# A change to a kernel

A Trainium2 kernel in raw Bass. Each change is traced through the code before it is run; then its result is given, and at the end why.

## The inputs

From the reference program:

~~~python
D_MODEL = 1024
BATCH = 1
SEQ = 1024
DEPTH = 1
N_MIXERS = 2
EPS = 1e-6
GDN_QK_HEADS = 8
GDN_V_HEADS = 16
GDN_HEAD_DIM = 128
GDN_CONV = 4
GDN_CHUNK = 64
GDN_QK_W = GDN_QK_HEADS * GDN_HEAD_DIM
GDN_V_W = GDN_V_HEADS * GDN_HEAD_DIM
GDN_CONV_W = 2 * GDN_QK_W + GDN_V_W
GDN_IN = GDN_CONV_W + GDN_V_W + 2 * GDN_V_HEADS
NSA_HEADS = 16
NSA_GROUPS = 4
NSA_HPG = NSA_HEADS // NSA_GROUPS
NSA_HEAD_DIM = 64
NSA_CMP_LEN = 32
NSA_CMP_STRIDE = 16
NSA_SLC_LEN = 64
NSA_TOP_K = 8
NSA_WINDOW = 512
NSA_QBLOCK = 128
NSA_Q_W = NSA_HEADS * NSA_HEAD_DIM
NSA_KV_W = NSA_GROUPS * NSA_HEAD_DIM
NSA_IN = 2 * NSA_Q_W + 6 * NSA_KV_W + 3 * NSA_HEADS
REL_BUCKETS = 32
REL_MAX_DIST = 128
NEG_INF = -1e30
N_HEADS_A = 4
HEAD_DIM_A = 64
W_A = N_HEADS_A * 2 * HEAD_DIM_A
N_HEADS_B = 4
HEAD_DIM_B = D_MODEL // 8
W_B = N_HEADS_B * HEAD_DIM_B
CONV_W = 4
Q_BLOCK = 128
MLSTM_CHUNK = 64
N_IN = 4 * W_A + 5 * W_B + 2 * N_HEADS_B + 2 * D_MODEL
_drawn_inputs = setup_inputs
def setup_inputs(seed=0):
    out = dict(first_inputs(seed))
    for name, value in second_inputs(seed + 1).items():
        if name != "x":
            out[name + "_2"] = value
    return out
def setup_inputs(seed=0):
    import zlib
    import numpy as np
    out = dict(_drawn_inputs(seed))
    spreads = {}
    factors = {'ada_b': 3.06}
    for name, (base, spread) in spreads.items():
        noise = np.random.default_rng([zlib.crc32(name.encode()), seed]).standard_normal(out[name].shape)
        drawn = base * np.exp(spread * noise) if base else spread * noise
        out[name] = jnp.asarray(drawn.astype(out[name].dtype))
    for name, factor in factors.items():
        out[name] = (out[name] * factor).astype(out[name].dtype)
    return out
~~~

## The kernel

This version passes the check below. Parts that the changes do not touch are left out, as marked.

~~~python
from contextlib import ExitStack
import numpy as np
import concourse.bass as bass
from concourse import mybir
F32 = mybir.dt.float32
F32R = mybir.dt.float32r
ALU = mybir.AluOpType
ACT = mybir.ActivationFunctionType
AX = mybir.AxisListType.X
P = 128
D = 1024
T = 1024
KD = D // P
NT = T // P
HALF = 512
# ... lines 16 to 33 left out
def stage_norm(nc, ctx, io, keep):
    own = ExitStack()
    with own:
        def sb(name, shape, dt=F32):
            return own.enter_context(nc.sbuf_tensor(name, shape, dt))
        def ps(name):
            return own.enter_context(nc.psum_tensor(name, [P, HALF], F32))
# ... lines 41 to 56 left out
        ps_ss = [ps("ps_ss0"), ps("ps_ss1")]
# ... lines 58 to 103 left out
        def scalar(act):
# ... lines 105 to 114 left out
            for i in range(2):
                nc.scalar.activation(rinv[:, i * HALF:(i + 1) * HALF], ps_ss[i][:], ACT.Ln,
# ... lines 117 to 119 left out
            for k in range(KD):
# ... lines 121 to 127 left out
                nc.scalar.activation(h_hi[:, k, :], h[:, k % 3, :], ACT.Copy).then_inc(hi_done, 1)
        def tensor(pe, pieces):
            pe.wait_ge(const_in, 32)
            for j in range(KD // 2):
                pe.wait_ge(pair_done, j + 1)
                for i in range(2):
                    last = nc.tensor.matmul(ps_ss[i][:], keep["ones"][:], sq[:, 2 * j % 4, i * HALF:(i + 1) * HALF],
# ... lines 135 to 197 left out
SLOTS = NT + 2
# ... lines 199 to 286 left out
        b, odd = c // 2, c % 2
        out.append(("read", c))
        if ahead and odd:
            out.append(("gram", i, b))
            if b:
                out.extend([("vmul", i, b - 1), ("kmul", i, b - 1)])
        elif ahead and c:
            out.extend([("vcols", i, b - 1), ("kcols", i, b - 1), ("grammul", i, b - 1)])
        out.append(("solve", c))
        if ahead and not odd:
            out.append(("dexp", i, b) if b else ("edge", i))
        out.append(("write", c))
        if ahead and odd and b < 3:
            out.append(("decay", i, b + 1))
    if ahead:
        out.extend([("grammul", i, 3), ("vcols", i, 3), ("kcols", i, 3), ("reset", i), ("vmul", i, 3), ("kmul", i, 3),
                    ("queries", i)])
    send(len(slices))
    out += [x for n, x in sorted(behind, key=lambda e: e[0])]
    at = out.index(("diag_in",))
    ahead = [n for n in range(at, at + 9) if out[n][0] == "weights"]
    if ahead:
        out.insert(ahead[0], out.pop(at))
    return out
def late(i, j):
    return (i - 1, N_CONV[i - 1] + Z_SHARE[i - 1] + j) if j < 0 else (i, j)
def stage_deltanet(nc, ctx, io, keep, norm):
    own = ExitStack()
    with own:
        def sb(name, shape, dt=F32):
            return own.enter_context(nc.sbuf_tensor(name, shape, dt))
        def ps(name):
            return own.enter_context(nc.psum_tensor(name, [P, HALF], F32))
        sem = nc.alloc_semaphore
        h_hi, h_lo, ident, ones = keep["h_hi"], keep["h_lo"], keep["ident"], keep["ones"]
        w_raw, w_hi, w_lo, tri, conv_w, adt = (keep[n] for n in ("w_raw", "w_hi", "w_lo", "tri", "conv_w", "adt"))
        pre = sb("pre", [P, 2, TAPS - 1 + T])
        qv = sb("qv", [P, 3, T])
        kT = sb("kT", [P, 2, T])
        rows = sb("rows", [P, 2, 2, T])
        qd = sb("qd", [P, 2, T])
        gam = sb("gam", [P, SLOTS, 2, P])
        at = sb("at", [P, NT, 2, P])
        vb = sb("vb", [P, NT, 2, P])
        kd = sb("kd", [P, NT, 2, P])
        U = sb("U", [P, NT, 2, P])
        AL = sb("AL", [P, BLK, BLK])
        UL = sb("UL", [P, BLK, BLK])
        lane_tmp = sb("lane_tmp", [P, 256])
        TD = sb("TD", [P, 2 * NT, 2 * BLK])
        PM = sb("PM", [P, 2 * NT, 2 * BLK])
        nsq = PM[:].rearrange("p u t -> p (u t)")[:, 0:HALF]
        nrm = [PM[:].rearrange("p u t -> p (u t)")[:, HALF:2 * HALF], sb("nrm", [P, HALF])[:]]
        S = sb("S", [P, 2, P])
        Dl = sb("Dl", [P, 2, P])
        vn = sb("vn", [P, 2, P])
        oT = sb("oT", [P, 2, 2, P])
        cols = sb("cols", [P, NT, 64])
        eg = sb("eg", [P, NT, V_HEADS])
        nbe = sb("nbe", [P, NT, V_HEADS])
        edl = sb("edl", [P, NT, 2])
# ... lines 348 to 356 stand in the diff
        N_IT = QK_HEADS + 1
        N_JOBS = JOB_AT[-1]
        plans = [plan(i) for i in range(N_IT)]
        cst = sem("b_cst")
        w_in = sem("b_w_in"); w_hi_done = sem("b_w_hi"); w_lo_done = sem("b_w_lo")
        half_done = sem("b_half"); evac_done = sem("b_evac"); conv_step = sem("b_conv")
        pad_set = sem("b_pad"); silu_done = sem("b_silu")
        nsq_done = sem("b_nsq"); nss_done = sem("b_nss"); nln = sem("b_nln"); nexp = sem("b_nexp"); nmul = sem("b_nmul")
        z_stored = [sem("b_zst0"), sem("b_zst1")]
        g_act = sem("b_gact"); g_dve = sem("b_gdve"); g_pe = sem("b_gpe"); g_out = sem("b_gout")
        rows_in = sem("b_rows")
        diff_done = sem("b_diff"); mask_done = sem("b_mask"); decay_done = sem("b_decay"); dbeta_done = sem("b_dbeta")
        edge_dve = sem("b_edged"); edge_act = sem("b_edgea"); gl_done = sem("b_gl"); qexp = sem("b_qexp"); qd_done = sem("b_qd")
        gram_ready = sem("b_gram"); gram_used = sem("b_gramu")
        v_ready = sem("b_vr"); vb_done = sem("b_vb"); k_ready = sem("b_kr"); kd_done = sem("b_kd")
        relayed = sem("b_relay"); al_in = sem("b_alin"); eye_in = sem("b_eyein"); lane_done = sem("b_lane")
        turned = sem("b_turned"); ul_out = sem("b_ulout"); diag_in = sem("b_diag"); u_zero = sem("b_uzero")
        merge_ready = sem("b_mready"); merge_act = sem("b_mact"); merge_dve = sem("b_mdve")
        read_ready = sem("b_read"); d_done = sem("b_d"); solve_ready = sem("b_solve"); vn_done = sem("b_vn")
        write_ready = sem("b_write"); state_ready = sem("b_state"); s_done = sem("b_s"); o_done = sem("b_o")
        o_stored = [sem("b_os0"), keep["o_stored"]]
        N_LANE = 2 * (BLK - 1)
        N_DIAG = 16 * (2 * NB - 1)
        N_ACT, N_DVE = 5, 4
        Uu = U[:].rearrange("p c a t -> p (c a) t")
        atu = at[:].rearrange("p c a t -> p (c a) t")
        TL = AL
        def job(i, j):
            return JOB_AT[i] + j
        def conv_dst(i, j):
            return (qv[:, 0, :], kT[:, i % 2, :], qv[:, 1, :], qv[:, 2, :])[j]
        def slot(i, c):
            return (NT * i + c) % SLOTS
        def gams(i, b):
            return gam[:, slot(i, 2 * b):slot(i, 2 * b) + 2]
        def job_bank(J, h):
            return (p_mone, p_mtwo)[h] if J == 1 else p_job[h]
        def k_bank(p):
            return p_job[p + 1 not in CARRIED] if p else p_mone
        def z_head(i, j):
            return job(i, j) - 1 - sum(N_CONV[:i + (j >= 0)])
        def behind_columns(J, h):
            return [i for i in range(2, N_IT) if (J, h) == (JOB_AT[i], i not in CARRIED)]
        def before(J):
            i = max(i for i in range(N_IT) if JOB_AT[i] <= J)
            return i, J - JOB_AT[i]
        def blk(n):
            return slice(n * BLK, (n + 1) * BLK)
        def grid(bank, lo, hi, w, n0, n1):
            return bank[lo:hi, 0:(n1 - n0) * w].rearrange("p (u t) -> p u t", t=w)
        with nc.Block() as block:
            @block.sync
            def _(sp):
                def load(J):
                    if J >= 1:
                        sp.wait_ge(w_lo_done, J)
                    sp.dma_start(w_raw[:], io["w1"][J]).then_inc(w_in, 16)
                def constants():
                    for dst, src in ((tri[:], io["tri"]), (conv_w[:], io["conv_w"]),
                                     (adt[32:48, 0:2], io["adt"])):
                        sp.dma_start(dst, src).then_inc(cst, 16)
                norm["sync"](sp, load, lambda: load(2), constants)
                for i in range(N_IT):
                    g = i - 1
                    for s in plans[i]:
# ... lines 422 to 480 left out
                        elif s[0] == "write":
                            g, c = i - 1, s[1]
                            sp.wait_ge(o_done, NT * g + c + 1)
                            sp.dma_start(io["o_scr"][2 * g:2 * g + 2, :, c * P:(c + 1) * P].rearrange("a p t -> p a t"),
                                         oT[:, c % 2]).then_inc(o_stored[c % 2], 16)
# ... lines 486 to 489 left out
            def _(pool):
                pool.wait_ge(cst, 48)
                for i in range(N_IT):
# ... lines 493 to 497 left out
                    for s in plans[i]:
# ... lines 499 to 517 left out
                        elif s[0] == "queries":
                            pool.wait_ge(qexp, s[1] + 1)
                            pool.wait_ge(nmul, 4 * (s[1] + 1))
                            nc.gpsimd.tensor_tensor(qd[:], qd[:], bc(qv[:, 0, :], 1, 2), ALU.mult).then_inc(qd_done, 1)
            @block.scalar
            def _(act):
                def evac(J, h, func=ACT.Copy):
                    act.wait_ge(half_done, 2 * J + h + 1)
                    nc.scalar.activation(pre[:, J % 2, TAPS - 1 + h * HALF:TAPS - 1 + (h + 1) * HALF], job_bank(J, h)[:],
                                         func).then_inc(evac_done, 1)
                norm["scalar"](act)
                def first_tap(i, j):
                    nc.scalar.activation(conv_dst(i, j), pre[:, job(i, j) % 2, 0:T], ACT.Copy,
# ... lines 531 to 551 left out
                for i in range(N_IT):
                    g = i - 1
                    for s in plans[i]:
                        if s[0] == "evac":
# ... lines 556 to 568 left out
                            evac(J, h, ACT.Copy if 0 <= j < N_CONV[i] else ACT.Silu)
                        elif s[0] == "gcols":
                            act.wait_ge(g_pe, 1)
                            nc.scalar.activation(cols[:].rearrange("p a b -> p (a b)"), p_turn[:], ACT.Copy
# ... lines 573 to 591 left out
                        elif s[0] == "nsquare":
                            w, h = s[1:]
                            m = 4 * i + 2 * w + h
                            src = (qv[:, 0, :] if w == 0 else kT[:, i % 2, :])[:, h * HALF:(h + 1) * HALF]
# ... lines 596 to 600 left out
                            nc.scalar.activation(nsq, src, ACT.Square).then_inc(nsq_done, 1)
                        elif s[0] == "norm":
                            w, h = s[1:]
                            m = 4 * i + 2 * w + h
                            act.wait_ge(nss_done, m + 1)
                            if m >= 2:
                                act.wait_ge(nmul, m - 1)
                            if m % 2 == 0:
                                nc.scalar.preload_act_table_set(EXP_LN)
                            nc.scalar.activation(nrm[m % 2], p_pre[:], ACT.Ln, bias=keep["eps"][:, 0:1]).then_inc(nln, 1)
                            act.wait_ge(nln, m + 1)
                            nc.scalar.activation(nrm[m % 2], nrm[m % 2], ACT.Exp, scale=-0.5,
                                                 bias=qbias[:, w:w + 1]).then_inc(nexp, 1)
                        elif s[0] == "dexp":
                            b = s[2]
                            act.wait_ge(mask_done, 4 * i + b + 1)
                            x = gams(i, b).rearrange("p a b c -> p (a b c)")
                            nc.scalar.activation(x, x, ACT.Exp).then_inc(decay_done, 1)
                        elif s[0] == "edge":
                            act.wait_ge(edge_dve, s[1] + 1)
                            nc.scalar.activation(edl[:], edl[:], ACT.Exp).then_inc(edge_act, 1)
                        elif s[0] == "reset":
                            p = s[1]
                            if p >= 1:
                                act.wait_ge(s_done, 17 * p)
                            act.wait_ge(rows_in, 64 * (p + 1))
                            nc.scalar.activation(gl[:], rows[:, 1, :, P - 1::P].rearrange("p a c -> p c a"),
                                                 ACT.Exp).then_inc(gl_done, 1)
                        elif s[0] == "queries":
                            p = s[1]
                            if p >= 1:
                                act.wait_ge(write_ready, NT * p)
                            act.wait_ge(rows_in, 64 * (p + 1))
                            nc.scalar.activation(qd[:], rows[:, 1, :, :], ACT.Exp).then_inc(qexp, 1)
                        elif s[0] == "merge":
                            q = s[1]
                            act.wait_ge(merge_ready, 4 * g + q + 1)
                            if q == 0:
                                act.wait_ge(nmul, 4 * min(i + 1, QK_HEADS))
                                nc.scalar.activation(PM[32:64, :, 0:BLK], grid(p_mone, 32, 64, BLK, 0, 16),
                                                     ACT.Copy).then_inc(merge_act, 1)
                            elif q == 1:
                                nc.scalar.activation(TD[32:64, :, 0:BLK], grid(p_turn, 32, 64, BLK, 0, 16),
                                                     ACT.Copy, scale=-1.0).then_inc(merge_act, 1)
                                nc.scalar.activation(Uu[0:32, :, 32:64], grid(p_turn, 0, 32, BLK, 0, 16),
                                                     ACT.Copy, scale=-1.0).then_inc(merge_act, 1)
                            elif q == 2:
                                nc.scalar.activation(PM[64:128, 0:8, :], grid(p_mone, 64, 128, 2 * BLK, 0, 8),
                                                     ACT.Copy).then_inc(merge_act, 1)
                            else:
                                nc.scalar.activation(Uu[0:64, 0:8, 64:128], grid(p_turn, 0, 64, 2 * BLK, 0, 8),
                                                     ACT.Copy, scale=-1.0).then_inc(merge_act, 1)
                        elif s[0] == "solve":
                            m = NT * g + s[1]
                            if m >= 1:
                                act.wait_ge(write_ready, m)
                            for a in range(2):
                                act.wait_ge(solve_ready, 2 * m + a + 1)
                                nc.scalar.activation(vn[:, a, :], p_head[a][:, P:2 * P], ACT.Copy).then_inc(vn_done, 1)
                        elif s[0] == "write":
                            c = s[1]
                            m = NT * g + c
# ... lines 663 to 670 stand in the diff
                    if h == 0 and k == 0:
                        pe.wait_ge(w_lo_done, J + 1)
                    if k == 0 and J >= 2:
                        pe.wait_ge(evac_done, 2 * (J - 1) + h + 1 if J > 2 else h + 1)
                    cut = slice(h * HALF, (h + 1) * HALF)
                    hi, lo = w_hi[:, J % 2, k * P:(k + 1) * P], w_lo[:, J % 2, k * P:(k + 1) * P]
                    if k == 0 and behind_columns(J, h):
                        pe.wait_ge(kd_done, 4 * behind_columns(J, h)[0])
                    bank = job_bank(J, h)[:]
                    nc.tensor.matmul(bank, hi, h_hi[:, k, cut], start=(k == 0), stop=False)
                    nc.tensor.matmul(bank, hi, h_lo[:, k, cut], start=False, stop=False)
                    last = nc.tensor.matmul(bank, lo, h_hi[:, k, cut], start=False, stop=(k == KD - 1))
                    if k == KD - 1:
                        last.then_inc(half_done, 1)
                def first_pieces(k):
                    for J in range(2):
                        for h in range(2):
                            piece(J, h, k)
                norm["tensor"](pe, first_pieces)
                for i in range(N_IT):
                    g = i - 1
                    for s in plans[i]:
                        if s[0] == "slice":
                            if job(i, s[1]) > 1:
                                piece(job(i, s[1]), s[2], s[3])
                        elif s[0] == "gcols":
                            pe.wait_ge(g_dve, 11)
                            pe.wait_ge(g_act, 5)
                            for t in range(NT):
                                last = nc.tensor.transpose(p_turn[:, 64 * t:64 * (t + 1)],
                                                           grow[0:64, t * P:(t + 1) * P], ident[0:64, 0:64])
                            last.then_inc(g_pe, 1)
                        elif s[0] == "nsum":
                            m = 4 * i + 2 * s[1] + s[2]
                            pe.wait_ge(nsq_done, m + 1)
                            if m >= 1:
                                pe.wait_ge(nln, m)
                            if i >= 1:
                                pe.wait_ge(gram_used, 8 * i)
                            nc.tensor.matmul(p_pre[:], ones[:], nsq, start=True, stop=True).then_inc(nss_done, 1)
                        elif s[0] == "gram":
                            p, b = s[1:]
                            pe.wait_ge(nmul, 4 * (p + 1))
                            if b >= 1:
                                pe.wait_ge(gram_used, 2 * (4 * p + b))
                            for t in range(2):
                                c = slice((2 * b + t) * P, (2 * b + t + 1) * P)
                                nc.tensor.matmul(p_pre[:, 256 * t:256 * t + P], kT[:, p % 2, c], kT[:, p % 2, c],
                                                 start=True, stop=True)
                                last = nc.tensor.matmul(p_pre[:, 256 * t + P:256 * t + 2 * P], kT[:, p % 2, c],
                                                        qv[:, 0, c], start=True, stop=True)
                            last.then_inc(gram_ready, 1)
                        elif s[0] == "vcols":
                            p, b = s[1:]
                            pe.wait_ge(silu_done, 4 * (p + 1))
                            if b >= 1:
                                pe.wait_ge(vb_done, 4 * p + b)
                            elif p >= 1:
                                pe.wait_ge(merge_act, N_ACT * p)
                            else:
                                pe.wait_ge(g_act, 6)
                            for t in range(2):
                                for a in range(2):
                                    last = nc.tensor.transpose(
                                        p_turn[:, (2 * t + a) * P:(2 * t + a + 1) * P],
# ... lines 736 to 739 left out
                            pe.wait_ge(nmul, 4 * (p + 1))
                            if b >= 1:
                                pe.wait_ge(kd_done, 4 * p + b)
                            elif p >= 1:
                                pe.wait_ge(evac_done, 2 * JOB_AT[p + 1] - (p + 1 in CARRIED))
                            for t in range(2):
                                last = nc.tensor.transpose(k_bank(p)[:, t * P:(t + 1) * P],
                                                           kT[:, p % 2, (2 * b + t) * P:(2 * b + t + 1) * P], ident[:])
                            last.then_inc(k_ready, 1)
                        elif s[0] == "merge":
                            q = s[1]
                            pe.wait_ge(merge_act, N_ACT * g + (0, 1, 2, 4)[q])
                            pe.wait_ge(merge_dve, N_DVE * g + q)
                            if q == 0:
                                pe.wait_ge(diag_in, N_DIAG * (g + 1))
                                pe.wait_ge(gram_used, 2 * 4 * (g + 1))
                                if g >= 1:
                                    pe.wait_ge(o_done, NT * g)
                                else:
                                    pe.wait_ge(kd_done, 4)
                                for u in range(2 * NT):
                                    for r, bank in enumerate((p_mone, p_mtwo)):
                                        top, low = blk(2 * r), blk(2 * r + 1)
                                        last = nc.tensor.matmul(bank[low, blk(u)], atu[top, u, low], TD[top, u, 0:BLK],
                                                                start=True, stop=True)
                            elif q == 1:
                                pe.wait_ge(vb_done, 4 * (g + 1))
                                for u in range(2 * NT):
                                    nc.tensor.matmul(p_turn[32:64, blk(u)], Uu[32:64, u, 32:64], PM[32:64, u, 0:BLK],
                                                     start=True, stop=True)
                                    nc.tensor.matmul(p_mtwo[64:96, blk(u)], PM[96:128, u, 0:BLK], Uu[96:128, u, 96:128],
                                                     start=True, stop=True)
                                    last = nc.tensor.matmul(p_turn[0:32, blk(u)], PM[32:64, u, 0:BLK],
                                                            Uu[32:64, u, 32:64], start=True, stop=True)
                            elif q == 2:
                                for u in range(2 * NT):
                                    bank, at_col = (p_mone, p_mtwo)[u // 8], u % 8 * 64
                                    last = nc.tensor.matmul(bank[64:128, at_col:at_col + 64], atu[0:64, u, 64:128],
                                                            TD[0:64, u, :], start=True, stop=True)
                            else:
                                for u in range(2 * NT):
                                    bank, at_col = (p_turn, p_mone)[u // 8], u % 8 * 64
                                    last = nc.tensor.matmul(bank[0:64, at_col:at_col + 64], PM[64:128, u, :],
                                                            Uu[64:128, u, 64:128], start=True, stop=True)
                            last.then_inc(merge_ready, 1)
                        elif s[0] == "read":
                            c = s[1]
                            for a in range(2):
                                pe.wait_ge(s_done, 17 * g + 1 + (2 * c - 1 + a if c else 0))
                                nc.tensor.matmul(p_head[a][:, 0:P], kT[:, g % 2, c * P:(c + 1) * P], S[:, a, :],
                                                 start=True, stop=True).then_inc(read_ready, 1)
                        elif s[0] == "solve":
                            c = s[1]
                            m = NT * g + c
                            pe.wait_ge(merge_act, N_ACT * (g + 1))
                            pe.wait_ge(merge_dve, N_DVE * (g + 1))
                            for a in range(2):
                                pe.wait_ge(d_done, 2 * m + a + 1)
                                nc.tensor.matmul(p_head[a][:, P:2 * P], U[:, c, a, :], Dl[:, a, :], start=True, stop=True
                                                 ).then_inc(solve_ready, 1)
                        elif s[0] == "write":
                            c = s[1]
# ... lines 802 to 816 stand in the diff
                def split(J):
                    dve.wait_ge(w_in, 16 * (J + 1))
                    if J >= 2:
                        dve.wait_ge(half_done, 2 * (J - 1))
                    nc.vector.tensor_copy(w_hi[:, J % 2, :], w_raw[:]).then_inc(w_hi_done, 1)
                    dve.wait_ge(w_hi_done, J + 1)
                    nc.vector.tensor_tensor(w_lo[:, J % 2, :], w_raw[:], w_hi[:, J % 2, :].bitcast(F32),
                                            ALU.subtract).then_inc(w_lo_done, 1)
                norm["vector"](dve, split)
                for q in range(2):
                    nc.vector.memset(pre[:, q, 0:TAPS - 1], 0.0).then_inc(pad_set, 1)
                nc.vector.memset(qbias[:, 0:1], float(np.log(DH ** -0.5))).then_inc(pad_set, 1)
                nc.vector.memset(qbias[:, 1:2], 0.0).then_inc(pad_set, 1)
                nc.vector.memset(grow, 0.0).then_inc(pad_set, 1)
                nc.vector.memset(adt[0:32, 1:2], 0.0).then_inc(pad_set, 1)
                nc.vector.memset(adt[0:32, 2:3], -1.0).then_inc(pad_set, 1)
                nc.vector.memset(adt[32:64, 2:3], 1.0).then_inc(pad_set, 1)
                split(2)
                def tap(i, j, q):
                    dst = conv_dst(i, j)
                    dve.wait_ge(conv_step, 16 * i + 4 * j + q)
                    w = conv_w[:, late(i, j)[0], late(i, j)[1], q:q + 1]
                    nc.vector.scalar_tensor_tensor(dst, pre[:, job(i, j) % 2, q:q + T], w, dst,
                                                   ALU.mult, ALU.add).then_inc(conv_step, 1)
                dve.wait_ge(cst, 48)
                dve.wait_ge(g_act, 2)
                nc.vector.scalar_tensor_tensor(gt1[0:48, :], gt0[0:48, :], -1.0, gt0[0:48, :],
                                               ALU.mult, ALU.min).then_inc(g_dve, 1)
                for q in range(1, TAPS):
                    tap(0, 0, q)
                dve.wait_ge(g_act, 4)
                nc.vector.scalar_tensor_tensor(gt0[0:48, :], gt0[0:48, :], 0.0, gt1[0:48, :],
                                               ALU.max, ALU.add).then_inc(g_dve, 1)
                dve.wait_ge(g_dve, 2)
                dve.wait_ge(pad_set, 8)
                nc.vector.tensor_scalar(gt1[32:48, :], gt0[32:48, :], adt[32:48, 0:1], -1.0,
                                        ALU.mult, ALU.mult).then_inc(g_dve, 1)
                dve.wait_ge(g_dve, 3)
                for t in range(NT):
                    c = slice(t * P, (t + 1) * P)
                    nc.vector.tensor_tensor_scan(grow[32:48, c], ones[32:48, :], gt1[32:48, c], 0.0,
                                                 ALU.mult, ALU.add).then_inc(g_dve, 1)
                for i in range(N_IT):
                    g = i - 1
                    for s in plans[i]:
                        if s[0] == "split" and 2 < job(i, s[1]) + 1 < N_JOBS:
                            split(job(i, s[1]) + 1)
                        elif s[0] == "gcols":
                            dve.wait_ge(g_act, 7)
                            nc.vector.scalar_tensor_tensor(nbe[:], cols[:, :, 0:16], -1.0, eg[:],
                                                           ALU.mult, ALU.mult).then_inc(g_dve, 1)
                        elif s[0] == "gates":
                            norm["vector_gate"](dve, s[1])
                        elif s[0] == "tap" and s[2] and (i, s[1]) != (0, 0):
                            tap(i, *s[1:])
                        elif s[0] == "norm":
                            w, h = s[1:]
                            m = 4 * i + 2 * w + h
                            src = (qv[:, 0, :] if w == 0 else kT[:, i % 2, :])[:, h * HALF:(h + 1) * HALF]
                            dve.wait_ge(nexp, m + 1)
                            nc.vector.tensor_tensor(src, src, nrm[m % 2], ALU.mult).then_inc(nmul, 1)
# ... lines 878 to 900 left out
                        elif s[0] == "reset":
# ... lines 902 to 905 left out
                            nc.vector.memset(S[:], 0.0).then_inc(s_done, 1)
                        elif s[0] == "grammul":
# ... lines 908 to 910 left out
                            pk = p_pre[:].rearrange("p (t k c) -> p t k c", t=2, k=2)
# ... lines 912 to 915 left out
                        elif s[0] == "vmul":
# ... lines 917 to 923 left out
                            nc.vector.tensor_tensor(
                                vb[:, 2 * b:2 * b + 2], p_turn[:].rearrange("p (t a c) -> p t a c", t=2, a=2),
# ... lines 926 to 955 left out
                        elif s[0] == "merge":
                            q = s[1]
                            dve.wait_ge(merge_ready, 4 * g + q + 1)
                            if q == 0:
                                dve.wait_ge(nmul, 4 * min(i + 1, QK_HEADS))
                                nc.vector.tensor_copy(PM[96:128, :, 0:BLK], grid(p_mtwo, 96, 128, BLK, 0, 16)
                                                      ).then_inc(merge_dve, 1)
                            elif q == 1:
                                nc.vector.tensor_scalar(Uu[64:96, :, 96:128], grid(p_mtwo, 64, 96, BLK, 0, 16), -1.0, None,
                                                        ALU.mult).then_inc(merge_dve, 1)
                            elif q == 2:
                                nc.vector.tensor_copy(PM[64:128, 8:16, :], grid(p_mtwo, 64, 128, 2 * BLK, 8, 16)
                                                      ).then_inc(merge_dve, 1)
                            else:
                                nc.vector.tensor_scalar(Uu[0:64, 8:16, 64:128], grid(p_mone, 0, 64, 2 * BLK, 8, 16), -1.0,
# ... lines 971 to 984 left out
                        elif s[0] == "write":
# ... lines 986 to 989 left out
                            for a in range(2):
                                dve.wait_ge(state_ready, 2 * m + a + 1)
                                nc.vector.scalar_tensor_tensor(S[:, a, :], S[:, a, :], gl[:, c, a:a + 1],
# ... lines 993 to 1001 left out
def stage_out(nc, io, keep, own):
    if True:
        def sb(name, shape, dt=F32):
            return own.enter_context(nc.sbuf_tensor(name, shape, dt))
# ... lines 1006 to 1025 left out
        both = sb("both", [P, KD])
        p_out = [own.enter_context(nc.psum_tensor(f"p_out{i}", [P, HALF], F32)) for i in range(6)]
        p_ss = [own.enter_context(nc.psum_tensor(f"p_ss{i}", [P, HALF], F32)) for i in range(2)]
# ... lines 1029 to 1085 left out
        def scalar(act):
# ... lines 1087 to 1099 left out
            def square(n):
# ... lines 1101 to 1105 left out
                nc.scalar.activation(sq_hi[:, n % 2, :], sq[:, n % 2, :], ACT.Copy).then_inc(sqhi_done, 1)
# ... lines 1107 to 1112 left out
            for n in range(V_HEADS):
# ... lines 1114 to 1116 left out
                for i in range(2):
                    nc.scalar.activation(rinv[:, i * HALF:(i + 1) * HALF], p_ss[i][:], ACT.Ln,
# ... lines 1119 to 1124 left out
                nc.scalar.activation(y(0, n), zb[:, n % 3, :], ACT.Copy).then_inc(yhi_done, 1)
# ... lines 1126 to 1128 left out
            for i in range(2):
                nc.scalar.activation(rin2[:, i * HALF:(i + 1) * HALF], p_s2[i][:], ACT.Ln, scale=1.0 / D,
# ... lines 1131 to 1133 left out
            for k in range(KD):
                act.wait_ge(hh, k + 1)
                nc.scalar.activation(h_hi[:, k, :], hn[k % 3], ACT.Copy).then_inc(hhi, 1)
                if k == 1:
                    act.wait_ge(y_done, V_HEADS)
                    act.wait_ge(ss2, 2)
                    for i in range(2):
                        nc.scalar.activation(rinv[:, i * HALF:(i + 1) * HALF], p_ss[i][:], ACT.Ln, scale=1.0 / D,
# ... lines 1142 to 1146 left out
            for i in range(2):
                nc.scalar.activation(keep["rin_col"][:, 4 * i:4 * i + 4], p_ss[i][:, 0::P], ACT.Copy
# ... lines 1149 to 1151 left out
        def tensor(pe, next_pieces):
            def sums(n):
# ... lines 1154 to 1156 left out
                for i in range(2):
                    cut = slice(i * HALF, (i + 1) * HALF)
# ... lines 1159 to 1164 left out
            def final_sums(r, part):
# ... lines 1166 to 1173 left out
                for i in range(2):
                    last = nc.tensor.matmul(bank[i][:], ones[:], src[:, r, i * HALF:(i + 1) * HALF],
# ... lines 1176 to 1178 left out
            for m, (q, n) in enumerate(steps):
# ... lines 1180 to 1184 left out
                for c in range(CH_PASS[q]):
# ... lines 1186 to 1188 left out
                    for i in range(2):
# ... lines 1190 to 1192 left out
                        cut = slice(i * HALF, (i + 1) * HALF)
# ... lines 1194 to 1212 left out
        def vector(dve, next_split):
            def drain(q):
                dve.wait_ge(w_used, V_HEADS * (q + 1))
                dve.wait_ge(x_in, 16 * KD)
                for c in range(CH_PASS[q]):
                    ch = first_ch[q] + c
                    for i in range(2):
                        cut = slice(i * HALF, (i + 1) * HALF)
# ... lines 1221 to 1384 left out
def stage_mix(nc, io, keep, own):
    if True:
        def sb(name, shape, dt=F32):
            return own.enter_context(nc.sbuf_tensor(name, shape, dt))
        def ps(name, n=HALF):
            return own.enter_context(nc.psum_tensor(name, [P, n], F32))
# ... lines 1391 to 1432 left out
        p_job = [ps("m_job0"), ps("m_job1")]
        p_sc = ps("p_sc", T)
        p_t = [ps("p_t0"), ps("p_t1")]
        p_s, p_u = ps("p_s"), ps("p_u")
# ... lines 1437 to 1464 left out
        def job_bank(J, h):
            return p_sc[:, h * HALF:(h + 1) * HALF] if J == 1 else p_job[h][:]
# ... lines 1467 to 1478 left out
        def piece(pe, J, h, k):
# ... lines 1480 to 1483 left out
            cut = slice(h * HALF, (h + 1) * HALF)
# ... lines 1485 to 1544 left out
        def scalar(act):
            def evac(J, h, out, func=ACT.Copy, scale=1.0):
                act.wait_ge(half_done, 2 * J + h + 1)
                nc.scalar.activation(out[:, h * HALF:(h + 1) * HALF], job_bank(J, h), func,
# ... lines 1549 to 1558 left out
            for i in range(N_IT):
                g = i - 1
                o, n = order[i]
                for s in plans[i]:
                    if s[0] == "evac":
                        J, h = s[1:]
                        name, head = MIX_LIST[J]
                        if name == "qa":
                            if h == 0 and i >= 2:
                                act.wait_ge(sc_ready, NSC * (i - 1))
                            evac(J, h, qa[:, i % 2, :], ACT.Copy, -(DA ** -0.5))
# ... lines 1570 to 1590 left out
                    elif s[0] == "gcols":
                        act.wait_ge(g_pe, 1)
                        nc.scalar.activation(cols[:, 0], p_t[0][:, 0:32].rearrange("p (t h) -> p t h", h=HB),
                                             ACT.Copy).then_inc(g_act, 1)
# ... lines 1595 to 1627 left out
                    elif s[0] == "blend":
# ... lines 1629 to 1632 left out
                        nc.scalar.activation(sc[:, t % 2, 1, 0:w], sc[:, t % 2, 1, 0:w], ACT.Copy,
                                             scale=r1[:, t % 2:t % 2 + 1]).then_inc(p1_done, 1)
                    elif s[0] == "cols":
# ... lines 1636 to 1641 left out
                        if w == 0:
                            if g >= 1:
                                act.wait_ge(app_ready, NT * g)
                            nc.scalar.activation(va[:, cut, :], src, ACT.Copy).then_inc(cols_done, 1)
                        elif w == 1:
# ... lines 1647 to 1649 left out
                            nc.scalar.activation(v1[:, cut, 0:P], src, ACT.Copy).then_inc(cols_done, 1)
                        else:
                            act.wait_ge(edge_act, 2 * g + 1)
                            for t in range(4):
                                last = nc.scalar.activation(kw[:, 4 * h + t, :], bank[:, t * P:(t + 1) * P], ACT.Copy,
                                                            scale=wk[:, 4 * h + t:4 * h + t + 1])
                            last.then_inc(cols_done, 1)
                    elif s[0] == "turn":
# ... lines 1658 to 1663 left out
                        nc.scalar.activation(PT[:, 4 * q:4 * q + nb, :].rearrange("p b c -> p (b c)"),
                                             p_t[o[s] % 2][:, 0:nb * P], ACT.Copy).then_inc(turn_cp, 1)
                    elif s[0] == "update":
# ... lines 1667 to 1671 left out
                        nc.scalar.activation(hb[:], p_u[:, 0:P], ACT.Copy, scale=den[:, 1:2]).then_inc(hb_done, 1)
                    elif s[0] == "out":
# ... lines 1674 to 1680 left out
                        nc.scalar.activation(hT[:, c * P:(c + 1) * P], p_u[:, 256:256 + P],
                                             ACT.Copy).then_inc(out_cp, 1)
        def tensor(pe):
            for i in range(N_IT):
                g = i - 1
                o, n = order[i]
                for s in plans[i]:
# ... lines 1688 to 1714 left out
                    elif s[0] == "score":
# ... lines 1716 to 1720 left out
                        a0, e = a * HALF, min((a + 1) * HALF, (t + 1) * P)
                        for c in range(2):
                            half = slice(DA * c, DA * (c + 1))
                            nc.tensor.matmul(p_sc[:, c * HALF:c * HALF + e - a0], qa[half, g % 2, t * P:(t + 1) * P],
# ... lines 1725 to 1776 left out
        def vector(dve):
# ... lines 1778 to 1820 left out
            for i in range(N_IT):
                g = i - 1
                o, n = order[i]
                for s in plans[i]:
# ... lines 1825 to 1858 left out
                    elif s[0] == "score":
# ... lines 1860 to 1862 left out
                        a0, e = a * HALF, min((a + 1) * HALF, w)
# ... lines 1864 to 1870 left out
                        for c in range(2):
                            nc.vector.tensor_tensor_reduce(
                                out=sc[:, t % 2, c, a0:e], in0=p_sc[:, c * HALF:c * HALF + e - a0],
# ... lines 1874 to 1936 left out
def stage_merge(nc, io, keep, own, mix):
    if True:
        def sb(name, shape, dt=F32):
            return own.enter_context(nc.sbuf_tensor(name, shape, dt))
        def ps(name):
            return own.enter_context(nc.psum_tensor(name, [P, HALF], F32))
# ... lines 1943 to 1958 left out
        banks = [ps(f"e_b{i}") for i in range(8)]
# ... lines 1960 to 2027 left out
        def scalar(act):
# ... lines 2029 to 2036 left out
            def gate(J, dst):
                G = J if J < KD else KD + MERGE_JOBS[J][1]
                act.wait_ge(job_done, J + 1)
                for i in range(2):
                    nc.scalar.activation(dst[:, i * HALF:(i + 1) * HALF], banks[2 * (G % 2) + i][:],
                                         ACT.Sigmoid).then_inc(sg_done, 1)
            def merged_hi(k):
                act.wait_ge(m3, k + 1)
                nc.scalar.activation(h_hi[:, k, :], mg[:, k, :], ACT.Copy).then_inc(mg_hi, 1)
            def wo_part(k):
                act.wait_ge(wo_in[k], 16)
                nc.scalar.activation(y_hi[:, k, :], wo_raw[k], ACT.Copy).then_inc(wo_hi, 1)
            square(0)
            for n in range(NY):
# ... lines 2051 to 2054 left out
                for i in range(2):
                    nc.scalar.activation(rinv[:, i * HALF:(i + 1) * HALF], p_ss[i][:], ACT.Ln, scale=1.0 / P,
# ... lines 2057 to 2082 left out
            for t in range(NT):
# ... lines 2084 to 2088 left out
                for i in range(2):
                    b = banks[2 * (t % 2) + i]
                    nc.scalar.activation(mg[:, 0, i * HALF:(i + 1) * HALF], b[:], ACT.Square,
# ... lines 2092 to 2096 left out
        def tensor(pe):
            def sums(n):
# ... lines 2099 to 2101 left out
                for i in range(2):
                    last = nc.tensor.matmul(p_ss[i][:], ones[:], sq[:, i * HALF:(i + 1) * HALF],
# ... lines 2104 to 2110 left out
            for J, (what, c) in enumerate(MERGE_JOBS):
# ... lines 2112 to 2116 left out
                if what == "ab":
# ... lines 2118 to 2122 left out
                    for q in range(2):
                        for i in range(2):
                            cut = slice(i * HALF, (i + 1) * HALF)
# ... lines 2126 to 2131 left out
                else:
# ... lines 2133 to 2135 left out
                    for i in range(2):
                        cut = slice(i * HALF, (i + 1) * HALF)
# ... lines 2138 to 2154 left out
            for t in range(NT):
# ... lines 2156 to 2160 left out
                for k in range(KD):
# ... lines 2162 to 2164 left out
                    for i in range(2):
                        c = slice(i * HALF, (i + 1) * HALF)
# ... lines 2167 to 2176 left out
        def vector(dve):
# ... lines 2178 to 2228 left out
            for J in range(KD, NJ):
# ... lines 2230 to 2235 left out
                if what == "ab":
# ... lines 2237 to 2242 left out
                    for i in range(2):
                        cut = slice(i * HALF, (i + 1) * HALF)
                        last = nc.vector.tensor_tensor(mg[:, c, cut], banks[4 + i][:], mg[:, c, cut], ALU.mult)
                    last.then_inc(m1, 1)
                    for i in range(2):
                        cut = slice(i * HALF, (i + 1) * HALF)
# ... lines 2249 to 2258 left out
            for t in range(NT):
# ... lines 2260 to 2262 left out
                for i in range(2):
                    c = slice(i * HALF, (i + 1) * HALF)
# ... lines 2265 to 2273 left out
                for i in range(2):
                    c = slice(i * HALF, (i + 1) * HALF)
# ... lines 2276 to 2281 left out
def stage_after(nc, ctx, io, keep):
    first, second, third = ExitStack(), ExitStack(), ExitStack()
    with ExitStack() as front:
        for name, shape, dt in (("m_raw", [P, KD * P], F32), ("m_hi", [P, 2, KD * P], F32R),
                                ("m_lo", [P, 2, KD * P], F32R)):
            keep[name] = front.enter_context(nc.sbuf_tensor(name, shape, dt))
# ... lines 2288 to 2350 left out
def _layout(inputs):
# ... lines 2352 to 2355 left out
    for g in range(QK_HEADS + 1):
        if g < QK_HEADS:
            own = [g * P, qk + g * P, 2 * qk + 2 * g * P, 2 * qk + (2 * g + 1) * P]
            conv.append(own)
            first += [[(0, c, P)] for c in own]
# ... lines 2361 to 2374 left out
    m = {
# ... lines 2376 to 2382 left out
        "conv_w": np.stack([np.stack([cw[:, c:c + P].transpose() for c in own], axis=1) for own in conv], axis=1),
# ... lines 2384 to 2402 left out
def build(nc, io):
    with ExitStack() as ctx:
        def sb(name, shape, dt=F32):
            return ctx.enter_context(nc.sbuf_tensor(name, shape, dt))
        keep = {
# ... lines 2408 to 2410 left out
            "const_in": ctx.enter_context(nc.semaphore("const_in")),
            "eps_set": ctx.enter_context(nc.semaphore("eps_set")),
            "o_stored": ctx.enter_context(nc.semaphore("o_stored")),
        }
        with nc.cleanup_on_exit(), ExitStack() as front:
            for name, shape, dt in (("w_raw", [P, KD * P], F32), ("w_hi", [P, 2, KD * P], F32R),
                                    ("w_lo", [P, 2, KD * P], F32R), ("tri", [P, P], F32),
                                    ("conv_w", [P, QK_HEADS, 4, TAPS], F32), ("adt", [P, 3], F32)):
                keep[name] = front.enter_context(nc.sbuf_tensor(name, shape, dt))
# ... lines 2420 to 2447 left out
~~~

## The check

Each version is built for the chip and then run in the instruction-level simulator with its race detector on. The run must end, and the outputs must be finite and agree with the reference within bounds. A version can fail by a data race, a semaphore race, a deadlock, NaN or inf, wrong values, a read of memory that it has not written, or a refusal by the build. The simulator fills memory that was never written with NaN and refuses most reads of bytes that still belong to an earlier tile.

## Change 1, to the kernel above

~~~diff
--- before.py
+++ after.py
@@ -348,9 +348,11 @@
         gl = sb("gl", [P, NT, 2])
         qbias = sb("qbias", [P, 2])
         p_job = [ps("p_job0"), ps("p_job1")]
-        p_mone, p_mtwo, p_turn, p_pre = ps("p_mone"), ps("p_mtwo"), ps("p_turn"), ps("p_pre")
+        p_both = own.enter_context(nc.psum_tensor("p_both", [P, 2 * HALF], F32))
+        p_mone, p_mtwo = p_both[:, 0:HALF], p_both[:, HALF:]
+        p_turn, p_pre = ps("p_turn"), ps("p_pre")
         p_head = [ps("p_head0"), ps("p_head1")]
-        p_query = [p_mone, p_mtwo]
+        p_query = p_both[:].rearrange("p (a c) -> p a c", a=2)[:, :, 0:P]
         grow = vb[:].rearrange("p a b c -> p (a b c)")[:, 0:T]
         gt0 = vb[:].rearrange("p a b c -> p (a b c)")[:, T:2 * T]
         gt1 = kd[:].rearrange("p a b c -> p (a b c)")[:, 0:T]
@@ -663,8 +665,7 @@
                             act.wait_ge(write_ready, m + 1)
                             if m >= 2:
                                 act.wait_ge(o_stored[c % 2], 16 * (m // 2))
-                            nc.scalar.activation(oT[:, c % 2].rearrange("p a c -> p (a c)"), p_query[c % 2][:, 0:256],
-                                                 ACT.Copy).then_inc(o_done, 1)
+                            nc.scalar.activation(oT[:, c % 2], p_query, ACT.Copy).then_inc(o_done, 1)
             @block.tensor
             def _(pe):
                 def piece(J, h, k):
@@ -802,15 +803,18 @@
                             m = NT * g + c
                             pe.wait_ge(qd_done, g + 1)
                             pe.wait_ge(kd_done, 4 * (g + 1))
-                            if m >= 2:
-                                pe.wait_ge(o_done, m - 1)
+                            if m >= 1:
+                                pe.wait_ge(o_done, m)
                             for a in range(2):
-                                o = p_query[c % 2][:, a * P:(a + 1) * P]
-                                nc.tensor.matmul(o, S[:, a, :], qd[:, a, c * P:(c + 1) * P], start=True, stop=False)
+                                nc.tensor.matmul(p_query[:, a, :], S[:, a, :], qd[:, a, c * P:(c + 1) * P],
+                                                 start=True, stop=False)
+                            for a in range(2):
                                 pe.wait_ge(vn_done, 2 * m + a + 1)
                                 nc.tensor.matmul(p_head[a][:, 2 * P:3 * P], kd[:, c, a, :], vn[:, a, :],
                                                  start=True, stop=True).then_inc(state_ready, 1)
-                                last = nc.tensor.matmul(o, vn[:, a, :], gam[:, slot(g, c), a, :], start=False, stop=True)
+                            for a in range(2):
+                                last = nc.tensor.matmul(p_query[:, a, :], vn[:, a, :], gam[:, slot(g, c), a, :],
+                                                        start=False, stop=True)
                             last.then_inc(write_ready, 1)
             @block.vector
             def _(dve):
~~~

### Trace

1. The diff, hunk by hunk.
 - Allocation: `ps("p_mone")` and `ps("p_mtwo")` become one tensor `p_both` [128, 1024] F32; `p_mone` and `p_mtwo` become its column halves; `p_query` becomes a [128, 2, 128] view with `a` selecting the half, columns 0:128.
 - ACT "write": one Copy from `p_query` to `oT[:, c % 2]`, incrementing `o_done`.
 - PE "write": the wait goes from `o_done >= m - 1` (m >= 2) to `o_done >= m` (m >= 1). The `a` loop splits in three: both S·qd matmuls, both state matmuls with the `vn_done` waits, both vn·gam matmuls.

2. Space and alignment. Before: job0, job1, mone, mtwo, turn, pre, head0, head1 are eight 2 KiB banks. Now: two banks, then 4 KiB for `p_both`, then four banks, which is 16 KiB per partition again. With allocation in this order `p_both` starts at byte 4096, so its halves are exactly banks 2 and 3, as before. A 1024-column PSUM tensor is also what `ps("p_sc", T)` asks for in `stage_mix`. The total fits exactly.

3. Do the old users of `p_mone` and `p_mtwo` still work on a view? `job_bank(J, h)[:]`, `k_bank(p)[:, t * P:(t + 1) * P]`, `bank[lo:hi, 0:(n1 - n0) * w].rearrange(...)` and `bank[low, blk(u)]` slice what is now an access pattern. The kernel already slices views: `gt1[32:48, c]` takes partitions and columns from a rearranged slice, and `(qv[:, 0, :] ...)[:, h * HALF:...]` slices a slice. `[:]` is a plain full slice. Open-ended slices such as `P - 1::P` occur too. Bytes and partitions are the same as before.

4. Shapes of the evacuation. `oT` is [P, 2, 2, P], so `oT[:, c % 2]` is [128, 2, 128]. `p_query` is [128, 2, 128] with steps 512 and 1. Element (p, a, t) goes to `oT[p, c%2, a, t]`, the place the old flat 256-column copy put a*128+t. The store `oT[:, c % 2]` to `o_scr` `"a p t -> p a t"` therefore still receives the same layout. Is a ScalarE read spanning two banks legal? The Trainium skill's advanced-details page says that TRN2 can read several PSUM banks with one instruction. The later dim steps 512 elements inside the same partition and stays within the 1024-column tensor, so nothing runs past a row.

5. Matmul outputs. `p_query[:, a, :]` is 128 fp32 columns at byte a*2048 of `p_both`, so each output stays in one bank: a=0 in bank 2, a=1 in bank 3.

6. Two accumulation groups are now open together: start a=0, start a=1, then the two `start=False` matmuls. Would the second start erase the first group's bits? The skill's PSUM page says that a first matmul clears its 2 KiB bank only. Bank 3 is cleared by a=1; bank 2 keeps its bits. The state matmuls between them use `start=True` in `p_head[a]`, banks 6 and 7. Each final matmul therefore adds onto its own partial sum. Had both heads stayed in one bank, as in the old `p_query[c % 2]` layout, this interleaving would have lost the first sum; the new layout avoids that.

7. Reuse of the banks without the c%2 double buffer. m = 0: no wait. m = 1: `o_done >= 1`, the copy of m=0. m = 2: `o_done >= 2`. m = 8 (g=1, c=0): `o_done >= 8`. m = 63: `o_done >= 63`. ACT increments `o_done` once per chunk, after the copy of both banks, so the value m means that copies 0..m-1 have finished. Old data is neither overwritten early nor is the bank written during the read. One engine, in order, increments the semaphore, so no other increment can meet the wait.

8. Does the tighter wait close a cycle? PE at write m needs ACT's write m-1. That copy waits for `write_ready >= m`, which PE gave at write m-1, and for `o_stored[c % 2]`, the store of copy m-3, (m-1)//2 stores of that parity; sync issues that store after `o_done` m-2. ACT then reaches solve m, which needs `write_ready >= m` and `solve_ready`, both from PE before write m. PE's `vn_done >= 2m+1` and `2m+2` are fed by solve m, which follows write m-1 on ACT. The shared plan emits read, solve, write per chunk, and ACT's items ahead of write c-1 also precede PE's write c. For m=1: PE write 0, ACT copy 0, ACT solve 1, PE write 1. No cycle appears; only overlap is lost.

9. First chunk of a group after the merges. Old chunk 0 wrote only `p_mone`; now it writes `p_mtwo` as well. Could a merge reader of `p_mtwo` still be running? Readers are DVE q=0, 1, 2 on `p_mtwo`, ACT q=0, 2 and DVE q=3 on `p_mone`. PE "solve" c=0 waits `merge_act >= 5*(g+1)` and `merge_dve >= 4*(g+1)` before write 0, so all of them have finished. Closed for g=0 and g=7 alike.

10. Other writers of banks 2 and 3 during a copy. Merge q=0 of group g waits `o_done >= 8g`: g=1 gives 8, all copies of group 0. `k_bank` uses `p_mone` only for p=0, and the merge of g=0 waits `kd_done >= 4`. `job_bank` uses these banks only for J=1. During a running copy, PE's read and solve go to `p_head`, grams to `p_pre`, value columns to `p_turn`, later slices and key columns to `p_job`. None touches bank 2 or 3 before the next wait of step 7.

11. S against the DVE update. DVE rewrites `S[:, a, :]` after `state_ready >= 2m+a+1`. PE order is query 0, query 1, state 0, state 1. The skill's TensorE page says that matmuls start and complete in program order, so state a finishing implies that query a has finished reading S. Is S ready for query 1? Read a=1 waits `s_done >= 17g+1+2c`: for c=1, 17g+3, both updates of chunk 0. Increments per m remain two, at a=0 then a=1, so DVE's counts hold.

12. vn, kd, gam. The last loop reads `vn[:, 0]` and `vn[:, 1]` after both `vn_done` waits. `write_ready` sits on the final matmul (a=1), after every read of vn, gam, kd and qd in program order; ACT rewrites vn at solve m+1 only after `write_ready >= m+1`. `state_ready` does not release any buffer read by the final loop other than S and `p_head`, neither of which that loop uses.

13. `p_head[a]` banks. State a writes bank 6 or 7 after `vn_done >= 2m+a+1`, so ACT's read of `p_head[a][:, P:2P]` is over. State 0 may run while ACT reads `p_head[1]`, a different bank. The next read into `p_head[a]` waits for the S update that consumed the state.

14. Weighing. Accumulation across banks, reuse after the copy, merge hand-over and S ordering all close on printed lines. The riskiest new access is chunk m's write to both banks right behind the single copy of chunk m-1; `pe.wait_ge(o_done, m)` closes it. The residual doubt is a hidden line using `p_mone` or `p_mtwo` as a tensor handle rather than a view. The forecast is a pass.

Verdict before the run: it passes the check (chance of passing: 90 in 100).

### Result

The version passed the check. It also gave the right result on a Trainium2 chip.

## Why change 1 passed

A near version failed with a data race:

~~~text
PsumBankConflict: PSUM bank conflict (core 0): PE WRITE(p_both) and the earlier Activation READ(p_both) both use PSUM bank 2, partitions 0-31, and nothing orders them: the earlier instruction is Activation instruction #114 and engine PE is only synchronized with Activation instructions through #112.
Prior Instruction I-1247 : ACT Activation wait:S[b_write]>=1 out=[dt.float32@oT_set:[[512, 128], [1, 256]]] in=[dt.float32@p_both_set:[[1024, 128], [512, 2], [1, 128]], 0, 1, 0] func=ActivationFunctionType.Copy  update:S[b_o]++1
[cut]
~~~

From that version to this one:

~~~diff
--- before.py
+++ after.py
@@ -353,5 +353,5 @@
         p_turn, p_pre = ps("p_turn"), ps("p_pre")
         p_head = [ps("p_head0"), ps("p_head1")]
-        p_query = p_both[:].rearrange("p (a q c) -> p a q c", a=2, c=P)
+        p_query = p_both[:].rearrange("p (a c) -> p a c", a=2)[:, :, 0:P]
         grow = vb[:].rearrange("p a b c -> p (a b c)")[:, 0:T]
         gt0 = vb[:].rearrange("p a b c -> p (a b c)")[:, T:2 * T]
@@ -666,5 +666,5 @@
                             if m >= 2:
                                 act.wait_ge(o_stored[c % 2], 16 * (m // 2))
-                            nc.scalar.activation(oT[:, c % 2], p_query[:, :, c % 2, :], ACT.Copy).then_inc(o_done, 1)
+                            nc.scalar.activation(oT[:, c % 2], p_query, ACT.Copy).then_inc(o_done, 1)
             @block.tensor
             def _(pe):
@@ -804,8 +804,8 @@
                             pe.wait_ge(qd_done, g + 1)
                             pe.wait_ge(kd_done, 4 * (g + 1))
-                            if m >= 2:
-                                pe.wait_ge(o_done, m - 1)
+                            if m >= 1:
+                                pe.wait_ge(o_done, m)
                             for a in range(2):
-                                nc.tensor.matmul(p_query[:, a, c % 2, :], S[:, a, :], qd[:, a, c * P:(c + 1) * P],
+                                nc.tensor.matmul(p_query[:, a, :], S[:, a, :], qd[:, a, c * P:(c + 1) * P],
                                                  start=True, stop=False)
                             for a in range(2):
@@ -814,5 +814,5 @@
                                                  start=True, stop=True).then_inc(state_ready, 1)
                             for a in range(2):
-                                last = nc.tensor.matmul(p_query[:, a, c % 2, :], vn[:, a, :], gam[:, slot(g, c), a, :],
+                                last = nc.tensor.matmul(p_query[:, a, :], vn[:, a, :], gam[:, slot(g, c), a, :],
                                                         start=False, stop=True)
                             last.then_inc(write_ready, 1)
~~~

The weak place is the write of chunk m into the banks that ACT has just been told to copy. `p_query` now puts head a in half a of `p_both`, so every chunk uses both banks, and the one Copy per chunk reads both. `pe.wait_ge(o_done, m)` makes PE wait for copies 0 to m-1; chunk 1 waits for one copy, chunk 63 for 63.

The near version kept `if m >= 2: pe.wait_ge(o_done, m - 1)` and gave `c % 2` different columns of the same two banks. Chunk 1 then had no wait on `o_done` at all. The message shows the copy guarded by `S[b_write]>=1`, chunk 0's, read in bank 2 with nothing ordering a PE write after it. That write is likely chunk 1's first query matmul; its operands are cut. Separate columns do not help: the message names bank and partitions, and the Trainium skill's PSUM page says that any two engines on one bank and quadrant collide, whatever the columns. In the passing kernel before the change, `p_query[c % 2]` chose a different bank, so the shorter wait was enough.

The interleaved groups also hold: a starting matmul clears written bits only in its own bank, and the two heads are in different banks.

The trace in hindsight. The forecast was right. Step 7 decided it: the count m covers every earlier copy, so no double buffer is needed. Step 6 closed the other real risk, that the second start would clear the first head's bits. Step 8's order of ACT's other work, and step 10's list of users during a copy, rest partly on left-out lines; the clean run settles both for the simulator. Step 14's doubt about a hidden use of `p_mone` or `p_mtwo` as a tensor handle is settled by the build. The near message places a read of `p_both` in bank 2, which agrees with step 2.

To carry over. When a change moves a PSUM double buffer from separate banks to separate columns or to one copy of both banks, recount the reuse wait per bank and quadrant: the previous chunk's evacuation must finish before the next matmul write.
